# A change to a kernel

A Trainium2 kernel in Tile. Each change is traced through the code before it is run; then its result is given, and at the end why.

## The inputs

From the reference program:

~~~python
D_MODEL = 1024
BATCH = 1
SEQ = 512
DEPTH = 2
GRID_W = 64
CTX_LEN = 256
SSD_HEAD_DIM = 64
SSD_INNER = D_MODEL
SSD_HEADS = SSD_INNER // SSD_HEAD_DIM
SSD_GROUPS = 4
SSD_STATE = 128
SSD_GN = SSD_GROUPS * SSD_STATE
SSD_CONV_W = 5
SSD_CONV_DIM = SSD_INNER + 2 * SSD_GN
SSD_CHUNK = 128
NA_HEAD_DIM = 64
NA_WIDTH = D_MODEL // 2
NA_HEADS = NA_WIDTH // NA_HEAD_DIM
NA_WIN_ROWS = 8
NA_WIN_COLS = 16
DIFF_SUB_DIM = 64
DIFF_HEADS = D_MODEL // (2 * DIFF_SUB_DIM)
Q_BLOCK = 128
ROPE_BASE = 10000.0
D_FF = ((8 * D_MODEL // 3 + 255) // 256) * 256
FFN_CONV_W = 3
ALPHA = (2.0 * DEPTH) ** 0.25
BETA = (8.0 * DEPTH) ** -0.25
LN_EPS = 1e-5
RMS_EPS = 1e-5
N_EVEN = (DEPTH + 1) // 2
N_ODD = DEPTH // 2
HYB_SPLITS = [SSD_INNER, SSD_INNER + SSD_CONV_DIM, SSD_INNER + SSD_CONV_DIM + 2 * SSD_HEADS, SSD_INNER + SSD_CONV_DIM + 2 * SSD_HEADS + NA_WIDTH, SSD_INNER + SSD_CONV_DIM + 2 * SSD_HEADS + 2 * NA_WIDTH]
HYB_OUT = SSD_INNER + NA_WIDTH
~~~

The reference program's inputs, by name, type and shape:

~~~text
x: float32 [1, 512, 1024]
c: float32 [1, 1024]
ctx: float32 [1, 256, 1024]
c_ctx: float32 [1024]
ada_w: float32 [2, 1024, 6144]
ada_b: float32 [2, 6144]
ln1_g: float32 [2, 1024]
ln1_b: float32 [2, 1024]
ln2_g: float32 [2, 1024]
ln2_b: float32 [2, 1024]
ffn_w_up: float32 [2, 1024, 5632]
ffn_conv_w: float32 [2, 3, 5632]
ffn_conv_b: float32 [2, 5632]
ffn_w_down: float32 [2, 2816, 1024]
hyb_w_in: float32 [1, 1024, 4640]
ssd_conv_w: float32 [1, 5, 2048]
ssd_conv_b: float32 [1, 2048]
ssd_a_log: float32 [1, 2, 16]
ssd_dt_bias: float32 [1, 2, 16]
ssd_d: float32 [1, 2, 16]
ssd_norm_w: float32 [1, 1024]
na_rpb: float32 [1, 8, 15, 31]
hyb_w_out: float32 [1, 1536, 1024]
diff_w_in: float32 [1, 1024, 3072]
diff_lambda: float32 [1, 4, 64]
diff_subln_w: float32 [1, 128]
diff_w_out: float32 [1, 1024, 1024]
~~~

## The kernel

This version passes the check below. Parts that the changes do not touch are left out, as marked.

~~~python
# ... lines 1 to 5 stand in the diff
from concourse import mybir
F32 = mybir.dt.float32
F32R = mybir.dt.float32r
I32 = mybir.dt.int32
AF = mybir.ActivationFunctionType
OP = mybir.AluOpType
AX = mybir.AxisListType.X
PSUM = bass.MemoryType.PSUM
DRAM = bass.MemoryType.DRAM
RIGHT = "right"
D = 1024
NX = 512
NCX = 256
NT = NX + NCX
KC = 8
GW = 64
D_FF = 2816
NF = D_FF // 128
H = 16
NEG = -1.0e30
ALPHA = (2.0 * 2) ** 0.25
LN_EPS = 1e-5
RMS_EPS = 1e-5
# ... lines 29 to 34 stand in the diff
    enter = st.enter_context
    dbg = dbg or {}
    def bcast(name, off, n, parts=128):
        t = T[name]
        return bass.AP(tensor=t.tensor, offset=t.offset + off, ap=[[0, parts], [1, n]])
    def dump(name, src):
        if name in dbg:
            nc.sync.dma_start(dbg[name], src)
    cst = enter(tc.tile_pool(name="cst", bufs=1))
    blk = enter(tc.tile_pool(name="blk", bufs=18))
    rawp = enter(tc.tile_pool(name="rawp", bufs=2))
    arp = enter(tc.tile_pool(name="arp", bufs=2))
    wf = enter(tc.tile_pool(name="wf", bufs=8))
    drp = enter(tc.tile_pool(name="drp", bufs=1, space=DRAM))
    pmm = enter(tc.tile_pool(name="pmm", bufs=3, space=PSUM))
    def load_c(name, shape, eng=None):
        t = cst.tile(shape, F32, name="c_" + name)
        (eng or nc.gpsimd).dma_start(t, T[name])
        return t
    cond0 = load_c("cond", [128, KC, 2], nc.sync)
    cond = cst.tile([128, KC, 32], F32, name="condp")
# ... lines 56 to 58 left out
    adab = load_c("ada_b", [128, 2, 6, KC], nc.scalar)
# ... lines 60 to 65 left out
    ident, trif, trib, ones = (cons[:, i] for i in range(4))
    modT, biased = {}, set()
    scrM = drp.tile([2, 6, 2, 4, 2, 128], F32, name="scrM")
    W = (wf, "w")
    wring = [W]
    wcount = [0]
    def wchunk(src, shape, gate=None):
        n = int(np.prod(shape))
        wp, tag = wring[wcount[0] % len(wring)]
        wcount[0] += 1
        hi = wp.tile([128, 1024], F32R, name="whi", tag=tag)
        lo = wp.tile([128, 1024], F32R, name="wlo", tag=tag)
        raw = rawp.tile([128, 1024], F32, name="raw", tag="raw")
        nc.sync.dma_start(raw[:, :n], src)
        if gate is not None:
            nc.gpsimd.tensor_tensor(raw, raw, gate, op=OP.mult)
        nc.scalar.activation(hi[:, :n], raw[:, :n], AF.Copy)
        nc.vector.tensor_tensor(lo[:, :n], raw[:, :n], hi[:, :n].bitcast(F32), op=OP.subtract)
        return [t[:, :n].rearrange("p (a b) -> p a b", a=shape[0]) for t in (hi, lo)]
# ... lines 85 to 95 stand in the diff
                    nc.tensor.matmul(ps[32 * j:32 * j + 32, 0:128], cond[:, k2 + i, :], raw[:, i, 128 * j:128 * j + 128],
                                     start=(k2 + i == 0), stop=(k2 + i == KC - 1))
            if k2 < KC - 2:
                yield
        AB = raw[:, 0, 0:128]
        nc.scalar.copy(AB, ps[:, 0:128])
# ... lines 102 to 119 stand in the diff
            biased.add((l, w))
            nc.vector.tensor_tensor(t, t, adab[:, l, w].unsqueeze(1).to_broadcast([128, 2, KC]), op=OP.add)
        return t
    def mod_params(l, which):
        sh, sc = modv(l, 3 * which), modv(l, 3 * which + 1)
        nc.vector.tensor_scalar(sc, sc, 1.0, None, op0=OP.add)
        return sc, sh
    def fold_ln(l, which, sc, sh):
        g, b = lnp[:, l, which, 0, :], lnp[:, l, which, 1, :]
        for s in range(2):
            t = cst.tile([128, KC], F32, name=f"fl{l}{which}{s}")
# ... lines 131 to 133 left out
    def gate_rows(l, which, s, psp, pool, name, tag):
        m = modv(l, 3 * which + 2)
        G = pool.tile([128, D], F32, name=name, tag=name)
        for hf in range(2):
            ps = psp.tile([128, 512], F32, name="gps", tag=tag)
            for q in range(4):
                dg = pool.tile([128, 128], F32, name="gdg", tag="dsq", bufs=2)
# ... lines 141 to 149 left out
    def alloc_u():
        ux = [blk.tile([128, 2, 512], F32R, name="ux", tag="b") for _ in range(KC)]
        uc = [blk.tile([128, 2, 2, 256], F32R, name="uc", tag="b") for _ in range(KC // 2)]
        return ux, uc
# ... lines 154 to 157 left out
    def u_x(u, kc, hl):
        return u[0][kc][:, hl, :]
    def u_c(u, kc, hl):
        return u[1][kc // 2][:, kc % 2, hl, :]
    PASS = ((0, 0), (0, 1), (1, 0))
# ... lines 163 to 165 left out
        for kc in range(KC):
# ... lines 167 to 169 left out
    def ct_x(ps, w, u, parts=1):
# ... lines 171 to 175 left out
    def tc_mm(ps, w, u, tt):
        n = len(PASS) * KC
        i = 0
        for kc in range(KC):
            for wi, ui in PASS:
                nc.tensor.matmul(ps, u_dst(u, kc, ui, tt), w[kc // 4][wi][:, kc % 4], start=(i == 0), stop=(i == n - 1))
                i += 1
    def evac(y, ps, G, hf, tmp, bs, eng):
        t = tmp.tile([128, 512], F32, name="ev", bufs=2)
        nc.vector.tensor_tensor(t, ps, G[:, 512 * hf:512 * hf + 512], op=OP.mult)
        yh = y[:, 512 * hf:512 * hf + 512]
        eng.tensor_tensor(yh, yh, t, op=OP.add)
        if bs is not None:
            nc.vector.bn_stats(bs[:, hf], yh)
    def add_ps(y, ps, hf, bs):
        yh = y[:, 512 * hf:512 * hf + 512]
        nc.vector.tensor_tensor(yh, yh, ps, op=OP.add)
        if bs is not None:
            nc.vector.bn_stats(bs[:, hf], yh)
    def new_stats(tmp):
        return tmp.tile([128, 2, 6], F32, name="bs", bufs=4)
# ... lines 197 to 202 left out
    def ln_to_u(y, bs, tt, u, sc, sh, tmp, psp, tag, utag="uf", ubufs=2):
        mu, rs = mu_rs(bs, tmp)
        nb = tmp.tile([128, 1], F32, name="nb", bufs=4)
        nc.vector.scalar_tensor_tensor(nb, mu, -1.0, rs, op0=OP.mult, op1=OP.mult)
        s = 0 if tt < 4 else 1
        for kg in range(2):
            ys = y[:, 512 * kg:512 * kg + 512]
            nc.vector.tensor_scalar(ys, ys, mu, rs, op0=OP.subtract, op1=OP.mult)
            tp = psp.tile([128, 4, 128], F32, name="lntp", tag=tag)
            for q in range(4):
                kc = 4 * kg + q
                nc.tensor.transpose(tp[:, q], y[:, 128 * kc:128 * kc + 128], ident)
            uf = tmp.tile([128, 4, 128], F32, name="uf", tag=utag, bufs=ubufs)
            for q in range(4):
                kc = 4 * kg + q
                scq, shq = sc[:, s, kc:kc + 1], sh[:, s, kc:kc + 1]
                nc.scalar.activation(u_dst(u, kc, 0, tt), tp[:, q], AF.Identity, bias=shq, scale=scq)
                if q % 2 == 0:
                    nc.scalar.activation(uf[:, q], tp[:, q], AF.Identity, bias=shq, scale=scq)
                else:
                    nc.vector.tensor_scalar(uf[:, q], tp[:, q], scq, shq, op0=OP.mult, op1=OP.add)
                eng = nc.gpsimd if q % 2 == 0 else nc.vector
                eng.tensor_tensor(u_dst(u, kc, 1, tt), uf[:, q], u_dst(u, kc, 0, tt).bitcast(F32), op=OP.subtract)
    def affine(y, gb):
        for c in range(0, D, 256):
            for t, op in zip(gb, (OP.mult, OP.add)):
                nc.gpsimd.tensor_tensor(y[:, c:c + 256], y[:, c:c + 256], t[:, c:c + 256], op=op)
    def gb_rows(l, which, pool, tag=None, bufs=None):
        out = []
        for i, nm in enumerate(("ln_g", "ln_b")):
            t = pool.tile([128, D], F32, name=f"gb{i}", tag=tag or f"gb{i}", bufs=bufs)
            nc.gpsimd.dma_start(t, bcast(nm, (l * 2 + which) * D, D))
            out.append(t)
        return out
    hyb = ExitStack()
    pss = hyb.enter_context(tc.tile_pool(name="pss", bufs=3, space=PSUM))
    pna = hyb.enter_context(tc.tile_pool(name="pna", bufs=2, space=PSUM))
    rr = cst.tile([128, 6], F32, name="rr")
    u = alloc_u()
    sc0 = cst.tile([128, 2, KC], F32, name="sc00")
    sh0 = cst.tile([128, 2, KC], F32, name="sh00")
# ... lines 244 to 278 stand in the diff
    sp = s1.enter_context(tc.tile_pool(name="sp", bufs=1))
    s2 = ExitStack()
    np_ = s2.enter_context(tc.tile_pool(name="np", bufs=1, side=RIGHT))
    sh6 = [128, 6, 32]
    dsum = sp.tile([128, 16], F32, name="dsum")
    dt = sp.tile(sh6, F32, name="dt")
    a = sp.tile(sh6, F32, name="a")
    acs = sp.tile(sh6, F32, name="acs")
    sd = sp.tile(sh6, F32, name="sd")
    cd = sp.tile(sh6, F32, name="cd")
    wst = sp.tile(sh6, F32, name="wst")
# ... lines 290 to 299 left out
    def dt_dense():
# ... lines 301 to 304 left out
        dtc.append(blk.tile([32, NT], F32, name="dtc", tag="b"))
        nc.scalar.copy(dtc[0][:, 0:512], dps[0:32])
        nc.scalar.copy(dtc[0][:, 512:768], dpc[0:32, 0:256])
    def time_steps():
        tp = pss.tile([128, 6, 32], F32, name="dtp", tag="ax")
        for tt in range(6):
# ... lines 311 to 313 left out
        nc.vector.tensor_tensor(v, tp, dtb.unsqueeze(1).to_broadcast(sh6), op=OP.add)
        nc.vector.scalar_tensor_tensor(e, v, -1.0, v, op0=OP.mult, op1=OP.max)
        nc.scalar.activation(e, e, AF.Exp, scale=-1.0)
# ... lines 317 to 356 left out
        nc.vector.tensor_scalar(acs, acs, -1.0, None, op0=OP.mult)
        nc.vector.tensor_tensor(dsum, dsk[:, 0], dsk[:, 1], op=OP.add)
    def conv5(ci, src, n, dst):
        nc.scalar.activation(dst, src, AF.Identity, bias=scw[:, ci, 5:6], scale=scw[:, ci, 2:3])
        for tap in (0, 1, 3, 4):
            d = tap - 2
# ... lines 363 to 387 stand in the diff
            for i in range(2):
                for j in range(2):
                    tt = 2 * t2 + i
                    nc.tensor.transpose(p[:, i, 128 * j:128 * j + 128], X[j][:, 128 * tt:128 * tt + 128], ident)
# ... lines 392 to 408 stand in the diff
        hs = slice(4 * g, 4 * g + 4)
        Bt = sp.tile([128, 6, 128], F32, name="Bt", bufs=1)
        for c0, cn in ((0, 4), (4, 2)):
            p = pss.tile([128, 4, 128], F32, name="btp", tag="ax")
            for c in range(cn):
                nc.tensor.transpose(p[:, c], Bc[:, 128 * (c0 + c):128 * (c0 + c) + 128], ident)
            nc.scalar.copy(Bt[:, c0:c0 + cn], p[:, 0:cn])
# ... lines 416 to 422 stand in the diff
        def scaled(c, w, name, eng):
            xd = sp.tile([128, 2, 4, 64], F32, name=name, tag="f2", bufs=4)
            eng.tensor_tensor(xd, xs[c].rearrange("p (h q) -> p h q", q=64).unsqueeze(1).to_broadcast(b4),
                              w[:, c, :, hs].unsqueeze(3).to_broadcast(b4), op=OP.mult)
            return xd
        xw = {}
        for k in range(5):
            for c in (FO[k], BO[k]):
                if c not in xw:
                    xw[c] = scaled(c, wsg, "xw", nc.gpsimd)
            p = pss.tile([128, 2, 256], F32, name="Sps", tag="ax")
# ... lines 434 to 438 left out
            else:
                nc.gpsimd.tensor_tensor(PV[k], PV[k - 1], cdk[:, k, :, hs].unsqueeze(3).to_broadcast(b4), op=OP.mult)
                nc.vector.tensor_tensor(pv, pv, p, op=OP.add)
            yield
        for c in (4, 5, 0, 1, 2, 3):
            E = blk.tile([128, 2, 4, 128], F32, name="E", tag="b")
            base = scr[g, c].rearrange("d h l -> (d h l)")
            nc.gpsimd.dma_start(E.rearrange("p d h l -> p (d h l)"), base.unsqueeze(0).to_broadcast([128, 1024]))
            nc.gpsimd.affine_select(out=E[:, 0], in_=E[:, 0], pattern=[[0, 4], [1, 128]], compare_op=OP.is_ge,
                                    fill=NEG, base=0, channel_multiplier=-1)
            nc.gpsimd.affine_select(out=E[:, 1], in_=E[:, 1], pattern=[[0, 4], [-1, 128]], compare_op=OP.is_ge,
                                    fill=NEG, base=0, channel_multiplier=1)
            for d in range(2):
# ... lines 452 to 461 stand in the diff
            ds_ = [d for d, k in ((0, kf), (1, kb)) if k > 0]
            for d in ds_:
                k = (kf, kb)[d]
                nc.tensor.matmul(op_[:, d], Cc[:, 128 * c:128 * c + 128], PV[k - 1][:, d].rearrange("p h q -> p (h q)"), start=True, stop=True)
            d0, d1 = ds_[0], ds_[-1] + 1
            nc.vector.tensor_tensor(t1[:, d0:d1], op_[:, d0:d1].rearrange("p d (h q) -> p d h q", q=64),
                                    sdg[:, c, d0:d1, hs].unsqueeze(3).to_broadcast([128, d1 - d0, 4, 64]), op=OP.mult)
            xD = sp.tile([128, 4, 64], F32, name="xD", tag="xD", bufs=2)
            nc.gpsimd.tensor_tensor(xD, xs[c].rearrange("p (h q) -> p h q", q=64),
# ... lines 471 to 481 stand in the diff
            nc.gpsimd.dma_start(scrY[c, :, 256 * g:256 * g + 256], yf)
            nc.scalar.activation(t1[:, 0].rearrange("p h q -> p (h q)"), yf, AF.Square, accum_out=ssq[:, c, g:g + 1])
            yield
    def cbm(t, o=0):
        return t[:, o:o + 512].rearrange("p (cb r c) -> p r cb c", cb=8, r=8)
    def nat(t):
        return t.rearrange("p (r cb c) -> p r cb c", cb=8, r=8)
    def dense_na(p):
        q = np_.tile([128, NT], F32, name="q", bufs=2)
        k = np_.tile([128, NT], F32, name="k", bufs=2)
        v = np_.tile([128, NT], F32, name="v")
        for i, (dst, sc_) in enumerate(((q, 0.125), (k, 1.0), (v, 1.0))):
            w = wchunk(T["w_qkv"][p, i], (KC, 128))
            px = pmm.tile([128, 512], F32, name="px", tag="mm")
            ct_x(px, w, u)
            pc = pmm.tile([128, 512], F32, name="pc", tag="mm")
            ct_c(pc[:, 0:256], w, u)
# ... lines 499 to 508 stand in the diff
            hp = slice(64 * e, 64 * e + 64)
            S = pool[0].tile([128, 512], F32, name="S", tag=pool[1])
            o = 0
            for k0, m in segs:
                nc.tensor.matmul(S[:, o:o + m], q[hp, qo:qo + 128], k[hp, k0:k0 + m], start=True, stop=True)
                o += m
# ... lines 515 to 522 stand in the diff
            nc.vector.tensor_scalar(P[:, 0:n], P[:, 0:n], nm[:, 1:2], None, op0=OP.mult)
            PT = S.rearrange("p (c q) -> p c q", q=128)
            o = 0
            for i, c in enumerate(chunks):
# ... lines 527 to 533 stand in the diff
                j = i
                while j < len(chunks) and toks[chunks[j]][1] == m:
                    j += 1
                nc.any.tensor_copy(Pt[0:m, i:j], PT[0:m, i:j])
                i = j
            Ss.append((S, Pt))
        av = Ss[0][0][:, 0:128]
        for e in range(2):
            hp = slice(64 * e, 64 * e + 64)
            for i, c in enumerate(chunks):
# ... lines 544 to 550 stand in the diff
            for i, c in enumerate(grp):
                o, n = toks[c]
                nc.tensor.transpose(tp[0:n, i], v[:, o:o + n], ident)
            for i, c in enumerate(grp):
                n = toks[c][1]
                nc.scalar.copy(V[0:n, c], tp[0:n, i])
        yield
        att = np_.tile([128, NT], F32, name="att")
# ... lines 559 to 598 stand in the diff
    nc.vector.tensor_reduce(ssr, ssq, axis=AX, op=OP.add)
    nc.vector.tensor_scalar(ssr, ssr, 1.0 / D, RMS_EPS, op0=OP.mult, op1=OP.add)
    nc.vector.tensor_copy(rr, rsqrt_(ssr, sp))
# ... lines 602 to 622 stand in the diff
                nc.tensor.transpose(tp[:, q], yr[:, 512 * kg + 128 * q:512 * kg + 128 * q + 128], ident)
# ... lines 624 to 677 stand in the diff
        n = NT if with_ctx else NX
        sR = ExitStack()
        fR = sR.enter_context(tc.tile_pool(name=f"fR{l}", bufs=1, side=RIGHT))
        acts = {}
        def conv3(ci, src, m, dst):
            f = fcw[:, l, ci]
            nc.scalar.activation(dst, src, AF.Identity, bias=f[:, 3:4], scale=f[:, 1:2])
            for tap in (0, 2):
                d = tap - 1
                lo, hi_ = max(0, -d), m - max(0, d)
                nc.vector.scalar_tensor_tensor(dst[:, lo:hi_], src[:, lo + d:hi_ + d], f[:, tap:tap + 1], dst[:, lo:hi_],
                                               op0=OP.mult, op1=OP.add)
        def up(j, parts):
            hv = []
            if with_ctx:
                pc = pmm.tile([128, 2, 256], F32, name="fpc", tag="mm")
            for i in range(2):
                w = wchunk(T["w_up"][l, j, i], (KC, 128))
                px = pmm.tile([128, 512], F32, name="fpx", tag="mm")
# ... lines 697 to 706 left out
            if not with_ctx or j % 6 < 4:
                at_ = fR.tile([128, 2, n], F32R, name="fact", bufs=4 if with_ctx else 6)
            else:
                at_ = six.tile([128, 2, n], F32R, name="fact", tag="six")
# ... lines 711 to 713 left out
        def down(gs):
# ... lines 715 to 718 left out
            for tt in range(n // 128):
                bs = new_stats(fL) if tail else None
                for hf in range(2):
                    ps = pd.tile([128, 512], F32, name="pdn", tag="ax")
# ... lines 723 to 752 left out
        fL = sL.enter_context(tc.tile_pool(name=f"fL{l}", bufs=1))
        pd = sL.enter_context(tc.tile_pool(name=f"pd{l}", bufs=3, space=PSUM))
        pt = sL.enter_context(tc.tile_pool(name=f"pt{l}", bufs=2, space=PSUM))
        G = [gate_rows(l, 1, s, pd, fL, f"G{s}", "ax") for s in range(2 if with_ctx else 1)]
# ... lines 757 to 784 left out
    def d_v(hp):
        w = wrows(T["w_dv"][hp], 2, (4, 256))
        V = six.tile([128, 6, 256], F32, name="dV", tag="six")
        for tt in range(6):
# ... lines 789 to 793 left out
        for _ in range(n):
            v = next(gen)
        return v
    V = take(d_v(0), 6)
# ... lines 798 to 803 left out
    dp = s7.enter_context(tc.tile_pool(name="dp", bufs=1))
# ... lines 805 to 821 left out
        raw = dp.tile([128, NX], F32, name="qraw", tag="qraw", bufs=2)
        nc.scalar.activation(raw, px, AF.Copy, scale=scale)
# ... lines 824 to 837 left out
        pc = pmm.tile([128, 512], F32, name="dpc", tag="mm")
# ... lines 839 to 858 left out
        for tt in range(4):
# ... lines 860 to 904 left out
        acts = []
# ... lines 906 to 920 left out
    def d_out(hs, acts, last=False):
        ws = [wchunk(T["w_do"][h], (1, 1024), G) for h in hs]
        n = 3 * len(hs)
        for tt in range(4):
            bs = new_stats(dp) if last else None
            for hf in range(2):
                ps = pmm.tile([128, 512], F32, name="dpo", tag="mm")
# ... lines 928 to 938 left out
    G = gate_rows(1, 0, 0, pmm, dp, "G", "mm")
    obs = []
    for h in range(8):
# ... lines 942 to 949 left out
        if h % 2 == 1:
            V = Vn
# ... lines 952 to 958 left out
    gb = gb_rows(1, 0, blk, "b")
# ... lines 960 to 963 left out
    for tt in range(4):
# ... lines 965 to 995 left out
def _na_bias(rpb):
    out = np.full((8, 4, 128, 256), NEG, np.float32)
    qi = np.arange(128)
    for b in range(4):
        _, k0, nl = NA_BLOCKS[b]
        qt = 128 * b + qi
        kt = k0 + np.arange(nl)
# ... lines 1003 to 1011 left out
def prep(inp):
    f = {k: np.asarray(v) for k, v in inp.items()}
    A = {}
# ... lines 1015 to 1032 left out
    A["sublnw"] = f["diff_subln_w"][0].reshape(128, 1)
    A["a_log"] = f["ssd_a_log"][0]
    A["dt_bias"] = f["ssd_dt_bias"][0]
    A["ssd_d"] = f["ssd_d"][0]
    A["lam"] = f["diff_lambda"][0]
    A["na_bias"] = _na_bias(f["na_rpb"][0]).reshape(4, 2, 4, 128, 256).transpose(0, 2, 3, 1, 4)
    w = f["hyb_w_in"][0]
    ar = np.arange
    A["w_z"] = np.stack([_tiles(w, 256 * g + ar(256)) for g in range(4)])
    A["w_x"] = np.stack([np.stack([_tiles(w, 1024 + 256 * g + 128 * i + ar(128)) for i in range(2)]) for g in range(4)])
# ... lines 1043 to 1049 stand in the diff
    A["w_dqk"] = np.stack([np.stack([_tiles(w, 1024 * i + 128 * h + ar(128)) for i in range(2)]) for h in range(8)])
    A["w_dv"] = np.stack([_tiles(w, 2048 + 256 * p + ar(256)) for p in range(4)])
    A["w_do"] = f["diff_w_out"][0].reshape(8, 128, 1024)
    FLAT = {"w_z": 1, "w_x": 2, "w_bc": 2, "w_qkv": 2, "w_out": 2, "w_up": 3, "w_dqk": 2, "w_dv": 1}
    for k, n in FLAT.items():
        a = np.ascontiguousarray(A[k])
        A[k] = a.reshape(a.shape[:n + 1] + (-1,))
    return {k: np.ascontiguousarray(v) for k, v in A.items()}
def kernel(**inputs):
    import concourse.bacc as _bacc
    from concourse.bass_utils import run_bass_kernel_spmd as _run
    arrays = prep(inputs)
    nc = _bacc.Bacc("TRN2", target_bir_lowering=False, num_devices=1)
    T = {}
# ... lines 1064 to 1070 stand in the diff
~~~

## The check

Each version is built for the chip and then run in the instruction-level simulator with its race detector on. The run must end, and the outputs must be finite and agree with the reference within bounds. A version can fail by a data race, a semaphore race, a deadlock, NaN or inf, wrong values, a read of memory that it has not written, or a refusal by the build. The simulator fills memory that was never written with NaN and refuses most reads of bytes that still belong to an earlier tile. Tile gives a tile its slot at its first write; tiles of one tag take their slots in the order in which the code first writes them, while other ready work may be reordered; a deadlock over slots is found when the kernel is built.

## Change 1, to the kernel above

~~~diff
--- before.py
+++ after.py
@@ -1,5 +1,6 @@
 import math
 from contextlib import ExitStack
+from itertools import chain
 import numpy as np
 import concourse.bass as bass
 import concourse.tile as tile
@@ -29,6 +30,8 @@
 LAM_INIT = 0.8 - 0.6 * math.exp(-0.3 * 1)
 CB_CHUNKS = [(0, 64), (64, 128), (192, 128), (320, 128), (448, 64)]
 NA_BLOCKS = [((0, 1), 0, 192), ((1, 2), 64, 256), ((2, 3), 192, 256), ((3, 4), 320, 192)]
+LOWER = 0
+FEV = 2
 def emit(tc, T, dbg=None):
     nc = tc.nc
     st = ExitStack()
@@ -85,11 +88,11 @@
     def wrows(src, n, shape):
         m = shape[0] * shape[1]
         return [wchunk(src[:, m * i:m * i + m], shape) for i in range(n)]
-    def ada_steps(l, w, h, pool, tag, rp=None, rtag=None):
+    def ada_steps(l, w, h, pool, tag):
         ps = pool.tile([128, 512], F32, name="adaps", tag=tag)
         src = T["ada_w"][l].rearrange("(k p) c -> p k c", p=128)
         for k2 in range(0, KC, 2):
-            raw = (rp or arp).tile([128, 2, 512], F32, name="araw", tag=rtag or "ar")
+            raw = arp.tile([128, 2, 512], F32, name="araw", tag="ar")
             nc.sync.dma_start(raw, src[:, k2:k2 + 2, 1024 * w + 512 * h:1024 * w + 512 * h + 512])
             for i in range(2):
                 for j in range(4):
@@ -102,18 +105,32 @@
         if (l, w) not in modT:
             modT[l, w] = cst.tile([128, 2, KC], F32, name=f"mod{l}{w}")
         m = modT[l, w][:, :, 4 * h:4 * h + 4]
-        if rp is not None:
-            nc.tensor.transpose(ps[:, 128:256], AB, ident)
-            nc.vector.tensor_copy(m, ps[:, 128:256].rearrange("p (j x) -> p x j", j=4)[:, 0:2])
-        else:
-            for j in range(4):
-                nc.sync.dma_start(scrM[l, w, h, j], AB[32 * j:32 * j + 2])
-            for s in range(2):
-                nc.sync.dma_start(m[:, s], scrM[l, w, h, :, s].rearrange("j p -> p j"))
+        for j in range(4):
+            nc.sync.dma_start(scrM[l, w, h, j], AB[32 * j:32 * j + 2])
+        for s in range(2):
+            nc.sync.dma_start(m[:, s], scrM[l, w, h, :, s].rearrange("j p -> p j"))
         yield
-    def ada(l, w, h, rp=None, rtag=None):
-        for _ in ada_steps(l, w, h, pmm, "mm", rp, rtag):
+    def ada(l, w, h):
+        for _ in ada_steps(l, w, h, pmm, "mm"):
             pass
+    def ada_first(w, q, pool):
+        ps = pna.tile([128, 512], F32, name="adaps", tag="na")
+        src = T["ada_w"][0].rearrange("(k p) c -> p k c", p=128)
+        for k4 in range(0, KC, 4):
+            raw = pool.tile([128, 4, 256], F32, name="araw", tag="st")
+            nc.sync.dma_start(raw, src[:, k4:k4 + 4, 1024 * w + 256 * q:1024 * w + 256 * q + 256])
+            for i in range(4):
+                for j in range(4):
+                    nc.tensor.matmul(ps[32 * j:32 * j + 32, 0:64], cond[:, k4 + i, :], raw[:, i, 64 * j:64 * j + 64],
+                                     start=(k4 + i == 0), stop=(k4 + i == KC - 1))
+        AB = raw[:, 0, 0:64]
+        nc.scalar.copy(AB, ps[:, 0:64])
+        if (0, w) not in modT:
+            modT[0, w] = cst.tile([128, 2, KC], F32, name=f"mod0{w}")
+        m = modT[0, w][:, :, 2 * q:2 * q + 2]
+        nc.tensor.transpose(ps[0:64, 128:256], AB, ident)
+        for r in range(2):
+            nc.vector.tensor_copy(m[64 * r:64 * r + 64], ps[0:64, 128 + 32 * r:256].rearrange("p (j x) -> p x j", x=32)[:, 0:2, 0::2])
     def modv(l, w):
         t = modT[l, w]
         if (l, w) not in biased:
@@ -244,35 +261,37 @@
     s0 = ExitStack()
     stp = s0.enter_context(tc.tile_pool(name="stp", bufs=20, side=RIGHT))
     def load_u(h):
-        ada(0, 1, h, stp, "st")
-        ada(0, 0, h, stp, "st")
-        ks = slice(4 * h, 4 * h + 4)
-        b4 = [128, 2, 4]
-        nc.vector.scalar_tensor_tensor(sc0[:, :, ks], modT[0, 1][:, :, ks], 1.0, adab[:, 0, 1, ks].unsqueeze(1).to_broadcast(b4),
+        ada_first(1, h, stp)
+        ada_first(0, h, stp)
+        ks = slice(2 * h, 2 * h + 2)
+        b2 = [128, 2, 2]
+        nc.vector.scalar_tensor_tensor(sc0[:, :, ks], modT[0, 1][:, :, ks], 1.0, adab[:, 0, 1, ks].unsqueeze(1).to_broadcast(b2),
                                        op0=OP.add, op1=OP.add)
-        nc.vector.tensor_tensor(sh0[:, :, ks], modT[0, 0][:, :, ks], adab[:, 0, 0, ks].unsqueeze(1).to_broadcast(b4), op=OP.add)
+        nc.vector.tensor_tensor(sh0[:, :, ks], modT[0, 0][:, :, ks], adab[:, 0, 0, ks].unsqueeze(1).to_broadcast(b2), op=OP.add)
         for part, n, s in (("xT", 512, 0), ("cT", 256, 1)):
-            per = 1024 // n
-            for k0 in range(4 * h, 4 * h + 4, per):
-                raw = stp.tile([128, per, n], F32, name="xraw", tag="st")
-                nc.sync.dma_start(raw, T[part][:, k0:k0 + per, :])
-                for i in range(per):
-                    kc = k0 + i
-                    scq, shq = sc0[:, s, kc:kc + 1], sh0[:, s, kc:kc + 1]
-                    hi, lo = (u_x if s == 0 else u_c)(u, kc, 0), (u_x if s == 0 else u_c)(u, kc, 1)
-                    nc.scalar.activation(hi, raw[:, i], AF.Identity, bias=shq, scale=scq)
-                    eng = nc.gpsimd if s == 1 else nc.vector
-                    eng.tensor_scalar(raw[:, i], raw[:, i], scq, shq, op0=OP.mult, op1=OP.add)
-                    eng.tensor_tensor(lo, raw[:, i], hi.bitcast(F32), op=OP.subtract)
+            raw = stp.tile([128, 2, n], F32, name="xraw", tag="st")
+            nc.sync.dma_start(raw, T[part][:, ks, :])
+            for i in range(2):
+                kc = 2 * h + i
+                scq, shq = sc0[:, s, kc:kc + 1], sh0[:, s, kc:kc + 1]
+                hi, lo = (u_x if s == 0 else u_c)(u, kc, 0), (u_x if s == 0 else u_c)(u, kc, 1)
+                nc.scalar.activation(hi, raw[:, i], AF.Identity, bias=shq, scale=scq)
+                eng = nc.gpsimd if s == 1 else nc.vector
+                eng.tensor_scalar(raw[:, i], raw[:, i], scq, shq, op0=OP.mult, op1=OP.add)
+                eng.tensor_tensor(lo, raw[:, i], hi.bitcast(F32), op=OP.subtract)
     load_u(0)
     dtw = wchunk(T["w_dt"].rearrange("p k n -> p (k n)"), (KC, 32))
-    wbc0 = wchunk(T["w_bc"][0, 0], (KC, 128))
+    wbc = [wchunk(T["w_bc"][0, 0], (KC, 128))]
     load_u(1)
+    wbc.append(wchunk(T["w_bc"][0, 1], (KC, 128)))
+    load_u(2)
+    load_u(3)
+    wpre = {(8, 0): wbc[0], (8, 1): wbc[1], (0, 0): wchunk(T["w_x"][0, 0], (KC, 128))}
     s0.close()
-    scw = load_c("scw", [128, 16, 6])
-    lnp = load_c("lnp", [128, 2, 2, 2, KC])
-    fcw = load_c("fcw", [128, 2, 2 * NF, 4])
-    sublnw = load_c("sublnw", [128, 1])
+    scw = load_c("scw", [128, 16, 6], nc.sync)
+    lnp = load_c("lnp", [128, 2, 2, 2, KC], nc.sync)
+    fcw = load_c("fcw", [128, 2, 2 * NF, 4], nc.sync)
+    sublnw = load_c("sublnw", [128, 1], nc.sync)
     scrY = drp.tile([6, 128, D], F32, name="scrY")
     scrA = drp.tile([4, 128, NT], F32, name="scrA")
     s1 = ExitStack()
@@ -363,25 +382,39 @@
             lo, hi_ = max(0, -d), n - max(0, d)
             nc.vector.scalar_tensor_tensor(dst[:, lo:hi_], src[:, lo + d:hi_ + d], scw[:, ci, tap:tap + 1], dst[:, lo:hi_],
                                            op0=OP.mult, op1=OP.add)
-    def xbc_slab(src, cis, tmp):
-        outs = []
-        pc = pmm.tile([128, 2, 256], F32, name="pc", tag="mm")
+    def xbc_slab(src, cis, tmp, outs):
+        pl, tg = (pss, "ax") if cis[0] == 0 else (pmm, "mm")
+        pc = pl.tile([128, 2, 256], F32, name="pc", tag=tg)
         for i, ci in enumerate(cis):
-            px = pmm.tile([128, 512], F32, name="px", tag="mm")
-            w = wbc0 if cis == (8, 12) and i == 0 else wchunk(src[i], (KC, 128))
+            px = pl.tile([128, 512], F32, name="px", tag=tg)
+            w = wpre.pop((cis[0], i), None) or wchunk(src[i], (KC, 128))
             ct_x(px, w, u)
             ct_c(pc[:, i], w, u)
             o = blk.tile([128, NT], F32, name="xt", tag="b") if tmp else sp.tile([128, NT], F32, name="xc", tag="xc", bufs=4)
-            if i == 1:
+            if i == 1 and cis != (8, 12):
                 fill()
             conv5(ci, px, 512, o[:, 0:512])
             conv5(ci, pc[:, i], 256, o[:, 512:768])
             nc.scalar.activation(o, o, AF.Silu)
             outs.append(o)
-        return outs
+            yield
     def dense_ssd(g):
-        BC = xbc_slab(T["w_bc"][g], (8 + g, 12 + g), False)
-        X = xbc_slab(T["w_x"][g], (2 * g, 2 * g + 1), True)
+        BC, X, zs = [], [], []
+        yield from xbc_slab(T["w_bc"][g], (8 + g, 12 + g), False, BC)
+        yield from xbc_slab(T["w_x"][g], (2 * g, 2 * g + 1), True, X)
+        if g == 0:
+            time_steps()
+        w = wrows(T["w_z"][g], 2, (4, 256))
+        for t2 in range(3):
+            pz = pmm.tile([128, 2, 256], F32, name="pz", tag="mm")
+            zt = sp.tile([128, 2, 256], F32, name="zs", tag="zs", bufs=3)
+            for i in range(2):
+                tc_mm(pz[:, i], w, u, 2 * t2 + i)
+            nc.scalar.activation(zt, pz, AF.Silu)
+            zs += [zt[:, 0], zt[:, 1]]
+        dense[g] = BC, X, zs
+        yield
+    def x_rows(BC, X, zs):
         xs = []
         for t2 in range(3):
             p = pmm.tile([128, 2, 256], F32, name="xtp", tag="mm")
@@ -392,17 +425,6 @@
             xt = sp.tile([128, 2, 256], F32, name="xs", tag="xs", bufs=6)
             nc.scalar.copy(xt, p)
             xs += [xt[:, 0], xt[:, 1]]
-        if g == 0:
-            time_steps()
-        w = wrows(T["w_z"][g], 2, (4, 256))
-        zs = []
-        for t2 in range(3):
-            pz = pmm.tile([128, 2, 256], F32, name="pz", tag="mm")
-            zt = sp.tile([128, 2, 256], F32, name="zs", tag="zs", bufs=3)
-            for i in range(2):
-                tc_mm(pz[:, i], w, u, 2 * t2 + i)
-            nc.scalar.activation(zt, pz, AF.Silu)
-            zs += [zt[:, 0], zt[:, 1]]
         return BC, xs, zs
     def ssd_group(g, BC, xs, zs):
         Bc, Cc = BC
@@ -416,7 +438,6 @@
         yield
         PVb = [blk.tile([128, 2, 2, 4, 64], F32, name="PV", tag="b") for _ in range(3)]
         PV = [PVb[k // 2][:, k % 2] for k in range(5)]
-        dtg = dt.rearrange("p c (d h) -> p c d h", d=2)
         wsg = wst.rearrange("p c (d h) -> p c d h", d=2)
         sdg = sd.rearrange("p c (d h) -> p c d h", d=2)
         b4 = [128, 2, 4, 64]
@@ -452,10 +473,13 @@
                 for h in range(4):
                     i = 16 * d + 4 * g + h
                     nc.scalar.activation(E[:, d, h], E[:, d, h], AF.Exp, bias=acs[:, c, i:i + 1])
+            M = E[:, 0]
+            for h in range(4):
+                nc.vector.tensor_scalar(E[:, 1, h], E[:, 1, h], dt[:, c, 16 + 4 * g + h:17 + 4 * g + h], None, op0=OP.mult)
+                nc.vector.scalar_tensor_tensor(M[:, h], M[:, h], dt[:, c, 4 * g + h:4 * g + h + 1], E[:, 1, h], op0=OP.mult, op1=OP.add)
             gp = pss.tile([128, 512], F32, name="gp", tag="ax")
             nc.tensor.matmul(gp[:, 0:128], Bc[:, 128 * c:128 * c + 128], Cc[:, 128 * c:128 * c + 128], start=True, stop=True)
-            for d in range(2):
-                nc.vector.tensor_tensor(E[:, d], E[:, d], gp[:, 0:128].unsqueeze(1).to_broadcast([128, 4, 128]), op=OP.mult)
+            nc.vector.tensor_tensor(M, M, gp[:, 0:128].unsqueeze(1).to_broadcast([128, 4, 128]), op=OP.mult)
             kf, kb = FO.index(c), BO.index(c)
             op_ = pss.tile([128, 2, 256], F32, name="op", tag="ax")
             t1 = sp.tile([128, 2, 4, 64], F32, name="t1", tag="f2", bufs=4)
@@ -471,11 +495,9 @@
                                     dsum[:, hs].unsqueeze(2).to_broadcast([128, 4, 64]), op=OP.mult)
             for d in ds_:
                 nc.gpsimd.tensor_tensor(xD, xD, t1[:, d], op=OP.add)
-            xd = scaled(c, dtg, "xd", nc.vector)
             dg = gp[:, 128:384].rearrange("p (h q) -> p h q", q=64)
             for h in range(4):
-                for d in range(2):
-                    nc.tensor.matmul(dg[:, h], E[:, d, h], xd[:, d, h], start=(d == 0), stop=(d == 1))
+                nc.tensor.matmul(dg[:, h], M[:, h], xs[c][:, 64 * h:64 * h + 64], start=True, stop=True)
             nc.vector.tensor_tensor(xD, xD, dg, op=OP.add)
             yf = xD.rearrange("p h q -> p (h q)")
             nc.vector.tensor_tensor(yf, yf, zs[c], op=OP.mult)
@@ -499,10 +521,12 @@
             for r in range(0, 8, 4):
                 nc.scalar.activation(cbm(dst)[:, r:r + 4], nat(px)[:, r:r + 4], AF.Copy, scale=sc_)
             nc.scalar.activation(dst[:, 512:768], pc[:, 0:256], AF.Copy, scale=sc_)
+            yield
         fill()
-        return q, k, v
+        densen[p] = q, k, v
+        yield
     toks = CB_CHUNKS + [(512, 128), (640, 128)]
-    def na_unit(q, k, V, qo, segs, chunks, bias, out, pool):
+    def na_unit(q, k, V, qo, segs, chunks, bias, out, pool, tp_, nb):
         n = sum(m for _, m in segs)
         Ss = []
         for e in range(2):
@@ -515,8 +539,8 @@
             if bias is not None:
                 m = segs[0][1]
                 nc.vector.tensor_tensor(S[:, 0:m], S[:, 0:m], bias[:, e, 256 - m:256], op=OP.add)
-            P = np_.tile([128, 512], F32, name="P", bufs=2)
-            nm = np_.tile([128, 2], F32, name="nm", bufs=4)
+            P = tp_.tile([128, 512], F32, name="P", bufs=nb)
+            nm = tp_.tile([128, 2], F32, name="nm", bufs=2 * nb)
             nc.vector.tensor_reduce(nm[:, 0:1], S[:, 0:n], axis=AX, op=OP.max, negate=True)
             nc.scalar.activation(P[:, 0:n], S[:, 0:n], AF.Exp, bias=nm[:, 0:1], accum_out=nm[:, 1:2])
             nc.vector.reciprocal(nm[:, 1:2], nm[:, 1:2])
@@ -527,7 +551,7 @@
                 m = toks[c][1]
                 nc.tensor.transpose(PT[0:m, i], P[:, o:o + m], ident)
                 o += m
-            Pt = np_.tile([128, 4, 128], F32, name="Pt", bufs=2)
+            Pt = tp_.tile([128, 4, 128], F32, name="Pt", bufs=nb)
             i = 0
             while i < len(chunks):
                 m = toks[chunks[i]][1]
@@ -544,7 +568,8 @@
                 m = toks[c][1]
                 nc.tensor.matmul(av[hp], V[0:m, c, hp], Ss[e][1][0:m, i], start=(i == 0), stop=(i == len(chunks) - 1))
         out(av)
-    def na_pair(p, q, k, v, pools):
+    def na_pair(p, q, k, v, pools, tp_=None, nb=2):
+        tp_ = tp_ or np_
         V = np_.tile([128, 7, 128], F32, name="V")
         for grp in ((1, 2, 3, 5), (6, 0, 4)):
             tp = pna.tile([128, 4, 128], F32, name="vtp", tag="na")
@@ -559,40 +584,49 @@
         anat = att[:, 0:512].rearrange("p (r cb c) -> p cb r c", cb=8, r=8)
         for b in range(4):
             chunks, k0, nl = NA_BLOCKS[b]
-            bt = np_.tile([128, 2, 256], F32, name="bt", bufs=1)
+            bt = tp_.tile([128, 2, 256], F32, name="bt", bufs=nb // 2)
             nc.sync.dma_start(bt, T["na_bias"][p, b])
             na_unit(q, k, V, 128 * b, [(k0, nl), (512, 256)], chunks + (5, 6), bt,
                     lambda av: nc.scalar.copy(anat[:, 2 * b:2 * b + 2], av.rearrange("p (cb r c) -> p cb r c", cb=2, r=8)),
-                    pools[b % len(pools)])
+                    pools[b % len(pools)], tp_, nb)
             yield
         for t in range(2):
             na_unit(q, k, V, 512 + 128 * t, [(512, 256)], (5, 6), None,
-                    lambda av: nc.scalar.copy(att[:, 512 + 128 * t:640 + 128 * t], av), pools[t % len(pools)])
+                    lambda av: nc.scalar.copy(att[:, 512 + 128 * t:640 + 128 * t], av), pools[t % len(pools)], tp_, nb)
             yield
         nc.sync.dma_start(scrA[p], att)
         dump(f"att{p}", att)
-    def run(*gens):
+    def run(gens, filler=(), lower=LOWER):
+        filler = iter(filler)
         gens = list(gens)
+        i = 0
         while gens:
             for g in list(gens):
                 if next(g, g) is g:
                     gens.remove(g)
+            i += 1
+            p = tc.cur_priority
+            tc.cur_priority = p + lower
+            if i % FEV == 0:
+                next(filler, None)
+            tc.cur_priority = p
+        for _ in filler:
+            pass
     dt_dense()
     PNA = (pna, "na")
-    dn = dense_na
+    dense, densen = {}, {}
     bg[:] = [(0, w, h) for w in (2, 4, 3, 5) for h in range(2)]
-    S = dense_ssd(0)
-    run(ssd_group(0, *S))
-    S = dense_ssd(1)
-    N = dn(0)
-    run(ssd_group(1, *S), na_pair(0, *N, [PNA]))
-    S = dense_ssd(2)
-    N = dn(1)
-    run(ssd_group(2, *S), na_pair(1, *N, [PNA]))
-    S = dense_ssd(3)
-    N = dn(2)
-    run(ssd_group(3, *S), na_pair(2, *N, [PNA]))
-    N = dn(3)
+    for _ in dense_ssd(0):
+        pass
+    S = x_rows(*dense[0])
+    for g in range(4):
+        gens = [ssd_group(g, *S)]
+        if g > 0:
+            gens.append(na_pair(g - 1, *N, [PNA]))
+        run(gens, chain(dense_ssd(g + 1) if g < 3 else (), dense_na(g)))
+        if g < 3:
+            S = x_rows(*dense[g + 1])
+        N = densen[g]
     while bg:
         fill()
     ssr = sp.tile([128, 6], F32, name="ssr")
@@ -602,21 +636,19 @@
     s1.close()
     s4 = ExitStack()
     op4 = s4.enter_context(tc.tile_pool(name="op4", bufs=1))
-    swx = ExitStack()
-    wx2 = swx.enter_context(tc.tile_pool(name="wx2", bufs=4))
-    wring[:] = [W, W, (wx2, "w")]
+    s5 = ExitStack()
+    np2 = s5.enter_context(tc.tile_pool(name="np2", bufs=1))
     nw = op4.tile([128, D], F32, name="nw")
     nc.gpsimd.dma_start(nw, bcast("normw", 0, D))
-    gb = gb_rows(0, 0, op4)
     sc1, sh1 = mod_params(0, 1)
     fold_ln(0, 0, sc1, sh1)
     G = [gate_rows(0, 0, s, pss, op4, f"G{s}", "ax") for s in range(2)]
     acts, atts, Yt = {}, {}, {}
-    def prep_y(tt, get):
+    def prep_y(tt):
         yr = arp.tile([128, D], F32, name="yr", tag="ar")
         nc.sync.dma_start(yr, scrY[tt])
         nc.vector.scalar_tensor_tensor(yr, yr, rr[:, tt:tt + 1], nw, op0=OP.mult, op1=OP.mult)
-        acts[tt] = get()
+        acts[tt] = [blk.tile([128, KC, 128], F32R, name=f"act{i}", tag="b") for i in range(2)]
         for kg in range(2):
             tp = pss.tile([128, 4, 128], F32, name="ytp", tag="ax")
             for q in range(4):
@@ -624,54 +656,61 @@
             ks = slice(4 * kg, 4 * kg + 4)
             nc.scalar.copy(acts[tt][0][:, ks], tp)
             nc.vector.tensor_tensor(acts[tt][1][:, ks], tp, acts[tt][0][:, ks].bitcast(F32), op=OP.subtract)
-    def prep_att(p, o, n, at_):
-        ar_ = op5.tile([128, 512], F32, name="ar", bufs=2)
-        nc.sync.dma_start(ar_[:, 0:n], scrA[p, :, o:o + n])
-        nc.scalar.copy(at_[:, 0], ar_[:, 0:n])
-        nc.vector.tensor_tensor(at_[:, 1], ar_[:, 0:n], at_[:, 0].bitcast(F32), op=OP.subtract)
-        atts[p, o] = at_
+    def prep_att(p):
+        ar_ = op5.tile([128, NT], F32, name="ar", bufs=2)
+        nc.sync.dma_start(ar_, scrA[p])
+        atts[p] = [op5.tile([128, NT], F32R, name=f"att{p}{i}") for i in range(2)]
+        nc.scalar.copy(atts[p][0], ar_)
+        nc.vector.tensor_tensor(atts[p][1], ar_, atts[p][0].bitcast(F32), op=OP.subtract)
     def load_res(tt):
         Yt[tt] = blk.tile([128, D], F32, name="y", tag="b")
         nc.sync.dma_start(Yt[tt], T["x_tc"][128 * tt:128 * tt + 128])
-    for tt in range(4):
-        prep_y(tt, lambda: [blk.tile([128, KC, 128], F32R, name=f"act{i}", tag="b") for i in range(2)])
-    run(na_pair(3, *N, [PNA, (pss, "ax")]))
+    def out_y():
+        for hf in range(2):
+            w = [wchunk(T["w_out"][hf, s], (2, 512)) for s in range(3)]
+            for tt in range(6):
+                ps = pmm.tile([128, 512], F32, name="po", tag="mm")
+                m = 0
+                for kt in range(6):
+                    for wi, ui in PASS:
+                        nc.tensor.matmul(ps, acts[tt][ui][:, kt], w[kt // 2][wi][:, kt % 2], start=(m == 0), stop=(m == 17))
+                        m += 1
+                evac(Yt[tt], ps, G[0 if tt < 4 else 1], hf, op4, None, nc.gpsimd)
+                yield
+    def out_att():
+        wring[:] = [W, W, (wx2, "w")]
+        w = [[wchunk(T["w_out"][hf, 3 + s], (2, 512)) for s in range(3)] for hf in range(2)]
+        wring[:] = [W]
+        for tt in range(6):
+            bs = new_stats(op4)
+            for hf in range(2):
+                ps = pmm.tile([128, 512], F32, name="po", tag="mm")
+                m = 0
+                for kt in range(6):
+                    for wi, ui in PASS:
+                        lhs = acts[tt][ui][:, 6 + kt] if kt < 2 else atts[kt - 2][ui][:, 128 * tt:128 * tt + 128]
+                        nc.tensor.matmul(ps, lhs, w[hf][kt // 2][wi][:, kt % 2], start=(m == 0), stop=(m == 17))
+                        m += 1
+                evac(Yt[tt], ps, G[0 if tt < 4 else 1], hf, op4, bs, nc.gpsimd if hf == 0 else nc.vector)
+            ln_to_u(Yt[tt], bs, tt, u2, sc1, sh1, op4, pss, "ax")
+    for tt in range(6):
+        prep_y(tt)
+    for tt in range(6):
+        load_res(tt)
+    run([na_pair(3, *N, [PNA, (pss, "ax")], np2, 4)], out_y(), 4000)
+    s5.close()
     s2.close()
     s2 = ExitStack()
     op5 = s2.enter_context(tc.tile_pool(name="op5", bufs=1, side=RIGHT))
+    wx2 = s2.enter_context(tc.tile_pool(name="wx2", bufs=4, side=RIGHT))
+    gb = gb_rows(0, 0, op5)
     for p in range(4):
-        prep_att(p, 0, 512, blk.tile([128, 2, 512], F32R, name="att2", tag="b"))
+        prep_att(p)
+    u2 = alloc_u()
+    out_att()
     for tt in range(6):
-        load_res(tt)
-    u2 = alloc_u()
-    def out_proj(tts, o):
-        for hf in range(2):
-            w = [c for s in range(3) for c in wrows(T["w_out"][hf, s], 2, (2, 512))]
-            for i, tt in enumerate(tts):
-                ps = pmm.tile([128, 512], F32, name="po", tag="mm")
-                m = 0
-                for kt in range(12):
-                    for wi, ui in PASS:
-                        lhs = acts[tt][ui][:, kt] if kt < 8 else atts[kt - 8, o][:, ui, 128 * i:128 * i + 128]
-                        nc.tensor.matmul(ps, lhs, w[kt // 2][wi][:, kt % 2], start=(m == 0), stop=(m == 35))
-                        m += 1
-                if hf == 0:
-                    stats[tt] = new_stats(op4)
-                evac(Yt[tt], ps, G[0 if tt < 4 else 1], hf, op4, stats[tt], nc.gpsimd if hf == 0 else nc.vector)
-                if hf == 1:
-                    ln_to_u(Yt[tt], stats[tt], tt, u2, sc1, sh1, op4, pss, "ax")
-        for tt in tts:
-            affine(Yt[tt], gb)
-            dump(f"h1_{tt}", Yt[tt])
-    stats = {}
-    for tt in (4, 5):
-        prep_y(tt, lambda: [op5.tile([128, KC, 128], F32R, name=f"actc{tt}{i}") for i in range(2)])
-    for p in range(4):
-        prep_att(p, 512, 256, op5.tile([128, 2, 256], F32R, name=f"attc{p}"))
-    out_proj(range(4), 0)
-    out_proj(range(4, 6), 512)
-    swx.close()
-    wring[:] = [W]
+        affine(Yt[tt], gb)
+        dump(f"h1_{tt}", Yt[tt])
     s2.close()
     six = enter(tc.tile_pool(name="six", bufs=2, side=RIGHT))
     def ffn(l, u, Y, with_ctx, u_next, last, close, pieces=()):
@@ -1043,7 +1082,7 @@
     A["w_bc"] = np.stack([np.stack([_tiles(w, 2048 + 512 * i + 128 * g + ar(128)) for i in range(2)]) for g in range(4)])
     A["w_dt"] = _tiles(w, 3072 + ar(32))
     A["w_qkv"] = np.stack([np.stack([_tiles(w, 3104 + 512 * i + 128 * p + ar(128)) for i in range(3)]) for p in range(4)])
-    A["w_out"] = f["hyb_w_out"][0].reshape(3, 4, 128, 2, 512).transpose(3, 0, 2, 1, 4)
+    A["w_out"] = f["hyb_w_out"][0].reshape(6, 2, 128, 2, 512).transpose(3, 0, 2, 1, 4)
     A["w_up"] = f["ffn_w_up"].reshape(2, KC, 128, 2, NF, 128).transpose(0, 4, 3, 2, 1, 5)
     A["w_down"] = f["ffn_w_down"].reshape(2, NF, 128, 1024)
     w = f["diff_w_in"][0]
@@ -1064,7 +1103,7 @@
     for k, a in arrays.items():
         T[k] = nc.dram_tensor("in_" + k, a.shape, mybir.dt.from_np(a.dtype), kind="ExternalInput").ap()
     T["out"] = nc.dram_tensor("out_0", (NX, D), F32, kind="ExternalOutput").ap()
-    with tile.TileContext(nc) as tc:
+    with tile.TileContext(nc, schedule_with_timeline_sim=True) as tc:
         emit(tc, T)
     r = _run(nc, [{"in_" + k: a for k, a in arrays.items()}], core_ids=[0])
     return r.results[0]["out_0"].reshape(1, NX, D)
~~~

### Trace

**Step 1. Hunks in order.**
- Import of `chain`; constants `LOWER`, `FEV`.
- `ada_steps`/`ada` lose `rp`, `rtag`; only the DRAM route through `scrM` stays.
- New `ada_first`: quarter vectors, PSUM tag "na", SBUF tag "st", PE transpose, copies into `modT[0, w]`.
- `load_u` by quarters; `wpre` holds three early weight chunks; four constants load on `nc.sync`.
- `xbc_slab`, `dense_ssd`, `dense_na` become generators; `x_rows` split off; PSUM "ax" for `cis[0] == 0`.
- `ssd_group`: two decay matrices folded into `M`; `xd` removed.
- `na_unit`/`na_pair` take a scratch pool and `nb`.
- `run` takes a filler and moves `tc.cur_priority`; main loop rebuilt.
- Output projection split into `out_y` and `out_att`; pools `np2`, `op5`, `wx2`, `gb` moved.
- `w_out` layout (6, 2, ...); a `TileContext` option.

**Step 2. `ada_first`.** `raw` is 4·256·4 = 4096 bytes, the size of the old "st" tile. The product for j lands in `ps[32 * j:32 * j + 32, 0:64]`, a quadrant of its own. The Trainium skill's PSUM page says `first_mm` clears bits per bank and quadrant, so four open groups do not disturb each other. The transpose of AB [128, 64] writes `ps[0:64, 128:256]`, and the element at row c, column 32j+x is vector column 256q+64j+c, sample x. Its home is kc = 2q + j//2, partition 64(j%2)+c. For r=0, 128 columns give j=0..3 and `0::2` picks 0, 2. For r=1, columns 160..255 give three blocks and pick j=1, 3. Each copy is [64, 2, 2] on both sides. The output starts at partition 64 while the input starts at 0. There is only one input, so the two-input quadrant hang of the VectorE page does not apply. Indices agree.

**Step 3. `load_u` quarters.** h=0 covers kc 0..1, h=2 covers 4..5, h=3 covers 6..7; sc0 and sh0 get exactly those slices before use. Tag "st" takes 6 tiles per call, 24 in all over 20 slots; the 21st waits on the first, whose readers all come earlier.

**Step 4. Early weights.** Tag "w" has 8 slots; `dtw`, two `wbc` and one `w_x` chunk take 2 each: full. Can the next chunk ever start? `dt_dense()` stands before `dense_ssd(0)` and spends `dtw`; then (8,0) and (8,1) are consumed before the i=1 chunk of `w_x`. Keys for g=1..3 are 9, 10, 11 and 2, 4, 6, so no stale key is popped.

**Step 5. Slots of `blk`, 18.** `u` holds 12. In `run` for g, PV holds 3 and next X holds 2: 17, leaving one for E. E(c) ends with its `dg` matmuls, which need nothing from a later E or from X. X waits at worst on an earlier E. dtc ends in `time_steps()`, before the PV of group 0. Tight, but no cycle.

**Step 6. Slots of `sp` and `np_`.** "xc" has 4: BC(g) and BC(g+1). "xs" has 6, with three per group, and `x_rows` comes after the run. "zs" has 3, and zs(g) is still live when the filler writes zs(g+1). Does that lock? The new activations hold up to three pz tiles in `pmm` until chunks of group g finish. The group uses `pss`, `sp` and `blk`; `na_pair` uses `pna`. Neither needs `pmm`, so the group goes on and frees "zs"; `dense_na` queues behind. `v` has one slot: its last readers are the transposes before the first yield of `na_pair(g-1)`, emitted in the first round, before any filler step. q and k have two slots for two pairs.

**Step 7. Main loop data.** g=0 fills `dense[1]` and `densen[0]`; g=2 fills `dense[3]`, `densen[2]`; g=3 only `densen[3]`. The tail loop in `run` drains the filler, so each key exists when read. N is first used at g=1 as pair 0; `na_pair(3)` gets `densen[3]`.

**Step 8. Folded `M`.** Formerly the sum over d of E[d]ᵀ·(x·dt_d), with dt on the partition (source) axis. Scaling row s of E by `dt[:, c, 16d+4g+h]` is the same product; index 4g+h serves d=0 and 16+4g+h serves d=1. `scalar_tensor_tensor` has both tensors at partition 0. The matmul takes M[:, h] [128, 128] and 64 columns of xs. Four single start/stop matmuls share the gp bank on disjoint columns; clearing bits does not change data, so earlier heads remain.

**Step 9. Attention scratch.** With `nb=2`, `bt` keeps one slot; with 4 it has two. PSUM stays at 3+3+2 banks.

**Step 10. Space.** The old last-pair phase held np_ (about 32.4 KB), gb 8192 and wx2 16384 beside op4's other tiles. Now np2 takes P 8192, Pt 8192, bt 4096 and small nm, in place of 24576: smaller. In `out_att`, op5 has ar 6144, att 24576, gb 8192, and wx2 has 16384 = 55296 bytes, against about 56960 in the old peak. np2 sits above op4 on the left and closes before anything later; op5 and wx2 close together on the right.

**Step 11. `w_out` and the two halves.** The row is 256s+128kk+p, so k-tile 2s+kk. `out_y` uses tiles 0..5; `out_att` uses s=3..5, tiles 6..11: kt 0, 1 are acts 6, 7, and kt=2 is `atts[0]`. The first evac adds G·part without statistics, the second takes them after each half's final sum. Six chunks through a ring of W, W, wx2 give four in W (8 slots) and two in wx2 (4 slots), whatever `wcount` is modulo 3.

**Step 12. `u2` against `acts`.** acts 12 + Yt 6 = 18. `ln_to_u` at tt=0 writes all eight ux tiles, yet only acts[0] has freed two slots. Is there a cycle? ux[2] needs acts[1], whose readers are tt=1 matmuls. Those use `pmm` and `wf`; their evacs use "ev" and `bs` (4 slots, enough for tt 0..3). None need u2 or `pss`, so ready work proceeds and acts 0..3 free eight slots. The four uc tiles come from acts 4 and 5 likewise; tt=4's `bs` waits only on tt=0 statistics. Afterwards 6+12 = 18.

**Step 13. Priorities and option.** `tc.cur_priority` and `schedule_with_timeline_sim` are not defined in printed lines; the Trainium skill does not say. Priorities alone change order, while dependencies and tag order remain. `fill` and `mu_rs` are left out.

**Step 14. Weighing.** No fault was followed to a failure. The riskiest new access is the u2 write under full `blk`, closed by the tt=1..3 matmuls needing neither u2 nor `pss`. Next is the "zs" wait, closed by the group's not using `pmm`. The forecast is a pass, with the remaining doubt on slot deadlock and the builder option.

Verdict before the run: it passes the check (chance of passing: 76 in 100).

### Result

The version passed the check.

## Why change 1 passed

A near version deadlocked:

~~~text
DeadlockException: Deadlock detected!
Tile bt_5654 (needed by I-5655, InstDMACopy from kernel.py::587) is waiting for a slot of tag 'bt' (without tag= or offset=, a tile's tag is its name) of pool 'np' (bufs=1); all of that tag's slots are held by bt_5608.
Tile S_5610 (needed by I-5611, InstMatmult from kernel.py::537) is waiting for a slot of tag 'na' of pool 'pna' (bufs=2); all of that tag's slots are held by vtp_5591, vtp_5600.
Tile V_5590 (needed by I-5596, InstTensorCopy from kernel.py::580) is waiting for a slot of tag 'V' (without tag= or offset=, a tile's tag is its name) of pool 'np' (bufs=1); all of that tag's slots are held by V_5573.
[cut]
~~~

From that version to this one (the hunks that bear on the fault; 7 others are left out):

~~~diff
--- before.py
+++ after.py
@@ -621,12 +622,10 @@
     for g in range(4):
         gens = [ssd_group(g, *S)]
-        if g > 1:
-            gens.append(na_pair(g - 2, *densen[g - 2], [PNA]))
-        fil = [dense_ssd(g + 1)] if g < 3 else [dense_na(2), dense_na(3)]
-        if 0 < g < 3:
-            fil.append(dense_na(g - 1))
-        run(gens, chain(*fil))
+        if g > 0:
+            gens.append(na_pair(g - 1, *N, [PNA]))
+        run(gens, chain(dense_ssd(g + 1) if g < 3 else (), dense_na(g)))
         if g < 3:
             S = x_rows(*dense[g + 1])
+        N = densen[g]
     while bg:
         fill()
@@ -697,5 +698,6 @@
     for tt in range(6):
         load_res(tt)
-    run([na_pair(2, *densen[2], [PNA]), na_pair(3, *densen[3], [(pss, "ax")])], out_y())
+    run([na_pair(3, *N, [PNA, (pss, "ax")], np2, 4)], out_y(), 4000)
+    s5.close()
     s2.close()
     s2 = ExitStack()
~~~

The easiest place to break is `V = np_.tile([128, 7, 128], F32, name="V")`: one slot, filled through `vtp` tiles from the two-slot tag "na", which S tiles of a pair given `PNA` also use.

In the near version, `run([na_pair(2, *densen[2], [PNA]), na_pair(3, *densen[3], [(pss, "ax")])], out_y())` interleaves two pairs. By code order, the first round writes pair 2's V_5573, then pair 3's vtp_5591 and vtp_5600, before pair 2's S_5610. Those two vtp tiles hold all of "na". The copies that would release them, the first of them I-5596, need V_5590, and V_5573 holds that slot. V_5573 is released only after pair 2's attention matmuls, which need S_5610, and S_5610 waits for "na". The cycle closes. bt_5654 waiting on bt_5608 is likely a consequence.

This version never has two pairs in one `run`: the loop appends only `na_pair(g - 1, *N, [PNA])`, and the last call is `run([na_pair(3, *N, [PNA, (pss, "ax")], np2, 4)], out_y(), 4000)`. Every S tile of a pair therefore precedes the next pair's `vtp` in code order, and can take "na" first. The deciding rule, first writes of one tag in code order, comes from the stated check; the held slots come from the message.

The trace in hindsight. The forecast was right. No step states a falsehood. The trace nevertheless missed the decisive risk: step 6 headed itself with `np_` and checked `v`, q and k, but not `V` against the "na" slots, and step 9 passed the attention scratch without S or `vtp`. Step 14 ranked u2 and "zs" highest. Steps 4, 6 and 13 rested partly on left-out lines (`dt_dense`, part of `ssd_group`, `fill`) or on unseen builder behaviour. The pass settles that u2, "zs" and the `TileContext` option caused no deadlock or refusal. It settles nothing about the chip (not run).

To carry over. When generators that share a pool are interleaved or regrouped, take each single-slot tile together with the PSUM tag that fills it, and check in code order that a later generator's staging tiles cannot take every slot that an earlier one still needs to release that tile.
